# Moving the rotary half-swap adds of the dilated branch from GpSimd to VectorE, with a separate GpSimd step for the key scaling

A Trainium2 kernel in raw Bass, reviewed for correctness before it was run.

## The reference

~~~python
import math
import jax, jax.numpy as jnp
from jax import lax
import numpy as np
D_MODEL = 1024
BATCH = 1
SEQ = 256
DEPTH = 2
RMS_EPS = 1e-6
ROPE_THETA = 10000.0
ATTN_Q_BLOCK = 128
MLA_HEADS = 4
MLA_NOPE_DIM = 128
MLA_ROPE_DIM = 64
MLA_V_DIM = 128
MLA_QK_DIM = MLA_NOPE_DIM + MLA_ROPE_DIM
MLA_Q_RANK = 384
MLA_KV_RANK = 256
MLA_WIDTH = MLA_HEADS * MLA_V_DIM
DN_HEADS = 4
DN_HEAD_DIM = 128
DN_WIDTH = DN_HEADS * DN_HEAD_DIM
DN_CONV = 4
DN_CHUNK = 64
DIL_WINDOWS = (128, 512, 2048)
DIL_DILATIONS = (1, 4, 16)
DIL_GROUPS = 3
DIL_HEADS_PER_GROUP = 4
DIL_HEAD_DIM = 128
DIL_QKV_WIDTH = DIL_GROUPS * DIL_HEADS_PER_GROUP * DIL_HEAD_DIM
DIL_WIDTH = DIL_HEADS_PER_GROUP * DIL_HEAD_DIM
DIL_BLOCK = 128
N_BRANCHES = 3
BRANCH_WIDTH = 512
IN_SPLITS = (MLA_Q_RANK, MLA_KV_RANK + MLA_ROPE_DIM, MLA_WIDTH,
             3 * DN_WIDTH, DN_HEADS, DN_HEADS, DN_WIDTH,
             3 * DIL_QKV_WIDTH, DIL_WIDTH,
             N_BRANCHES * D_MODEL)
IN_WIDTH = (MLA_Q_RANK + MLA_KV_RANK + MLA_ROPE_DIM + MLA_WIDTH
            + 3 * DN_WIDTH + 2 * DN_HEADS + DN_WIDTH
            + 3 * DIL_QKV_WIDTH + DIL_WIDTH + N_BRANCHES * D_MODEL)
kernel_name = "hybrid_mla_gdn_dilated_gated_merge"
def rms_norm(x, g):
    xf = x.astype(jnp.float32)
    y = xf * lax.rsqrt(jnp.mean(xf * xf, axis=-1, keepdims=True) + RMS_EPS)
    return (y * g.astype(jnp.float32)).astype(x.dtype)
def l2_normalize(x):
    return x * lax.rsqrt(jnp.sum(x * x, axis=-1, keepdims=True) + 1e-6)
def rope_tables(positions, dim):
    inv_freq = 1.0 / (ROPE_THETA ** (jnp.arange(0, dim, 2, dtype=jnp.float32) / dim))
    ang = positions.astype(jnp.float32)[..., None] * inv_freq
    return jnp.cos(ang), jnp.sin(ang)
def apply_rope(x, cos, sin):
    half = x.shape[-1] // 2
    xf = x.astype(jnp.float32)
    x1, x2 = xf[..., :half], xf[..., half:]
    c, s = cos[:, :, None, :], sin[:, :, None, :]
    return jnp.concatenate([x1 * c - x2 * s, x2 * c + x1 * s], axis=-1).astype(x.dtype)
def split_last(t, sizes):
    cuts, acc = [], 0
    for size in sizes[:-1]:
        acc += size
        cuts.append(acc)
    return jnp.split(t, cuts, axis=-1)
def causal_depthwise_conv(x, w):
    k = w.shape[0]
    return lax.conv_general_dilated(
        x, w[:, None, :].astype(x.dtype), window_strides=(1,), padding=[(k - 1, 0)],
        dimension_numbers=('NWC', 'WIO', 'NWC'), feature_group_count=x.shape[-1])
def causal_block_attention(q, k, v, scale):
    B, S, H, dk = q.shape
    dv = v.shape[-1]
    nb = S // ATTN_Q_BLOCK
    q_blocks = jnp.moveaxis(q.reshape(B, nb, ATTN_Q_BLOCK, H, dk), 1, 0)
    k_pos = jnp.arange(S)
    def one_block(args):
        q_blk, blk = args
        s = jnp.einsum('bqhd,bkhd->bhqk', q_blk, k, preferred_element_type=jnp.float32) * scale
        q_pos = blk * ATTN_Q_BLOCK + jnp.arange(ATTN_Q_BLOCK)
        s = jnp.where(k_pos[None, :] <= q_pos[:, None], s, -jnp.inf)
        p = jax.nn.softmax(s, axis=-1)
        return jnp.einsum('bhqk,bkhd->bqhd', p.astype(v.dtype), v)
    o = lax.map(one_block, (q_blocks, jnp.arange(nb)))
    return jnp.moveaxis(o, 0, 1).reshape(B, S, H, dv)
def mla_branch(q_lat, kv_lat, cos, sin, q_a_norm_g, w_q_b, kv_a_norm_g, w_kv_b, q_norm_g, k_norm_g):
    B, S, _ = q_lat.shape
    q = jnp.einsum('bsr,re->bse', rms_norm(q_lat, q_a_norm_g), w_q_b).reshape(B, S, MLA_HEADS, MLA_QK_DIM)
    c_kv, k_pe = kv_lat[..., :MLA_KV_RANK], kv_lat[..., MLA_KV_RANK:]
    kv = jnp.einsum('bsr,re->bse', rms_norm(c_kv, kv_a_norm_g), w_kv_b).reshape(B, S, MLA_HEADS, MLA_NOPE_DIM + MLA_V_DIM)
    k_nope, v = kv[..., :MLA_NOPE_DIM], kv[..., MLA_NOPE_DIM:]
    q_nope = rms_norm(q[..., :MLA_NOPE_DIM], q_norm_g[:MLA_NOPE_DIM])
    q_pe = apply_rope(rms_norm(q[..., MLA_NOPE_DIM:], q_norm_g[MLA_NOPE_DIM:]), cos, sin)
    k_nope = rms_norm(k_nope, k_norm_g[:MLA_NOPE_DIM])
    k_pe = apply_rope(rms_norm(k_pe, k_norm_g[MLA_NOPE_DIM:])[:, :, None, :], cos, sin)
    q_full = jnp.concatenate([q_nope, q_pe], axis=-1)
    k_full = jnp.concatenate([k_nope, jnp.broadcast_to(k_pe, (B, S, MLA_HEADS, MLA_ROPE_DIM))], axis=-1)
    o = causal_block_attention(q_full, k_full, v, MLA_QK_DIM ** -0.5)
    return o.reshape(B, S, MLA_WIDTH)
def chunk_gated_delta_rule(q, k, v, g, beta):
    B, S, H, dk = q.shape
    dv = v.shape[-1]
    C = DN_CHUNK
    N = S // C
    def chunks(t):
        t = jnp.moveaxis(t, 2, 1)
        return t.reshape(B, H, N, C, *t.shape[3:])
    q, k, v, g, beta = (chunks(t) for t in (q, k, v, g, beta))
    gc = jnp.cumsum(g, axis=-1)
    idx = jnp.arange(C)
    incl = idx[:, None] >= idx[None, :]
    strict = idx[:, None] > idx[None, :]
    decay = jnp.exp(jnp.where(incl, gc[..., :, None] - gc[..., None, :], -jnp.inf))
    k_beta = k * beta[..., None]
    lower = jnp.where(strict, jnp.einsum('bhncd,bhnmd->bhncm', k_beta, k) * decay, 0.0)
    rhs = jnp.concatenate([v * beta[..., None], k_beta * jnp.exp(gc)[..., None]], axis=-1)
    sol = lax.linalg.triangular_solve(lower + jnp.eye(C, dtype=lower.dtype), rhs, left_side=True, lower=True)
    u, w = sol[..., :dv], sol[..., dv:]
    qk = jnp.einsum('bhncd,bhnmd->bhncm', q, k) * decay
    def step(state, inp):
        q_i, k_i, u_i, w_i, gc_i, qk_i = inp
        v_new = u_i - jnp.einsum('bhcd,bhde->bhce', w_i, state)
        o_i = (jnp.einsum('bhcd,bhde->bhce', q_i * jnp.exp(gc_i)[..., None], state)
               + jnp.einsum('bhcm,bhme->bhce', qk_i, v_new))
        g_last = gc_i[..., -1:]
        state = (state * jnp.exp(g_last)[..., None]
                 + jnp.einsum('bhcd,bhce->bhde', k_i * jnp.exp(g_last - gc_i)[..., None], v_new))
        return state, o_i
    xs = tuple(jnp.moveaxis(t, 2, 0) for t in (q, k, u, w, gc, qk))
    state0 = jnp.zeros((B, H, dk, dv), jnp.float32)
    _, o = lax.scan(step, state0, xs)
    o = jnp.moveaxis(o, 0, 2).reshape(B, H, S, dv)
    return jnp.moveaxis(o, 1, 2)
def gated_deltanet_branch(qkv, a, b, conv_w, a_log, dt_bias, out_norm_g):
    B, S, _ = qkv.shape
    mixed = jax.nn.silu(causal_depthwise_conv(qkv, conv_w)).astype(jnp.float32)
    q, k, v = jnp.split(mixed, 3, axis=-1)
    q = l2_normalize(q.reshape(B, S, DN_HEADS, DN_HEAD_DIM)) * (DN_HEAD_DIM ** -0.5)
    k = l2_normalize(k.reshape(B, S, DN_HEADS, DN_HEAD_DIM))
    v = v.reshape(B, S, DN_HEADS, DN_HEAD_DIM)
    beta = jax.nn.sigmoid(b.astype(jnp.float32))
    g = -jnp.exp(a_log.astype(jnp.float32)) * jax.nn.softplus(a.astype(jnp.float32) + dt_bias.astype(jnp.float32))
    o = chunk_gated_delta_rule(q, k, v, g, beta)
    return rms_norm(o, out_norm_g).astype(qkv.dtype).reshape(B, S, DN_WIDTH)
def dilated_window_attention(q, k, v, window, dilation):
    B, S, H, hd = q.shape
    reach = window // dilation
    L = S // dilation
    nb = -(-L // DIL_BLOCK)
    Lp = nb * DIL_BLOCK
    def to_blocks(t):
        t = jnp.swapaxes(t.reshape(B, L, dilation, H, hd), 1, 2)
        t = jnp.pad(t, ((0, 0), (0, 0), (0, Lp - L), (0, 0), (0, 0)))
        return t.reshape(B, dilation, nb, DIL_BLOCK, H, hd)
    def with_previous(t):
        prev = jnp.pad(t[:, :, :-1], ((0, 0), (0, 0), (1, 0), (0, 0), (0, 0), (0, 0)))
        return jnp.concatenate([prev, t], axis=3)
    qb = to_blocks(q)
    kb = with_previous(to_blocks(k))
    vb = with_previous(to_blocks(v))
    s = jnp.einsum('bgnqhd,bgnkhd->bgnhqk', qb, kb, preferred_element_type=jnp.float32) * (hd ** -0.5)
    qi = jnp.arange(DIL_BLOCK)[:, None]
    kc = jnp.arange(2 * DIL_BLOCK)[None, :]
    dist = DIL_BLOCK + qi - kc
    band = (dist >= 0) & (dist <= reach)
    has_prev = (jnp.arange(nb) > 0)[:, None, None] | (kc >= DIL_BLOCK)[None]
    valid = band[None] & has_prev
    s = jnp.where(valid[:, None], s, -jnp.inf)
    m = jnp.max(s, axis=-1, keepdims=True)
    e = jnp.exp(s - m)
    den = jnp.sum(e, axis=-1)
    o = jnp.einsum('bgnhqk,bgnkhd->bgnqhd', e, vb.astype(jnp.float32)) / jnp.swapaxes(den, -1, -2)[..., None]
    lse = jnp.swapaxes(m[..., 0] + jnp.log(den), -1, -2)
    def from_blocks(t):
        t = t.reshape(B, dilation, Lp, *t.shape[4:])[:, :, :L]
        return jnp.swapaxes(t, 1, 2).reshape(B, S, *t.shape[3:])
    return from_blocks(o), from_blocks(lse)
def dilated_branch(qkv, cos, sin, q_norm_g, k_norm_g):
    B, S, _ = qkv.shape
    n_heads = DIL_GROUPS * DIL_HEADS_PER_GROUP
    q, k, v = (t.reshape(B, S, n_heads, DIL_HEAD_DIM) for t in jnp.split(qkv, 3, axis=-1))
    q = apply_rope(rms_norm(q, q_norm_g), cos, sin)
    k = apply_rope(rms_norm(k, k_norm_g), cos, sin)
    grp = (B, S, DIL_GROUPS, DIL_HEADS_PER_GROUP, DIL_HEAD_DIM)
    q, k, v = q.reshape(grp), k.reshape(grp), v.reshape(grp)
    outs, lses = [], []
    for gi in range(DIL_GROUPS):
        o_g, lse_g = dilated_window_attention(q[:, :, gi], k[:, :, gi], v[:, :, gi], DIL_WINDOWS[gi], DIL_DILATIONS[gi])
        outs.append(o_g)
        lses.append(lse_g)
    wts = jax.nn.softmax(jnp.stack(lses, axis=0), axis=0)
    o = jnp.sum(wts[..., None] * jnp.stack(outs, axis=0), axis=0)
    return o.reshape(B, S, DIL_WIDTH).astype(qkv.dtype)
def hybrid_layer(x, cos_r, sin_r, cos_h, sin_h, norm_g, w_in, mla_q_a_norm_g, mla_w_q_b,
                 mla_kv_a_norm_g, mla_w_kv_b, mla_q_norm_g, mla_k_norm_g, dn_conv_w, dn_a_log,
                 dn_dt_bias, dn_out_norm_g, dil_q_norm_g, dil_k_norm_g, w_branch, w_out):
    B, S, _ = x.shape
    h = rms_norm(x, norm_g)
    proj = jnp.einsum('bsd,de->bse', h, w_in)
    (q_lat, kv_lat, z_a, dn_qkv, dn_a, dn_b, z_b, dil_qkv, z_c, gate_logits) = split_last(proj, IN_SPLITS)
    y_a = mla_branch(q_lat, kv_lat, cos_r, sin_r, mla_q_a_norm_g, mla_w_q_b, mla_kv_a_norm_g,
                     mla_w_kv_b, mla_q_norm_g, mla_k_norm_g)
    y_b = gated_deltanet_branch(dn_qkv, dn_a, dn_b, dn_conv_w, dn_a_log, dn_dt_bias, dn_out_norm_g)
    y_c = dilated_branch(dil_qkv, cos_h, sin_h, dil_q_norm_g, dil_k_norm_g)
    ys = jnp.stack([y_a * jax.nn.silu(z_a), y_b * jax.nn.silu(z_b), y_c * jax.nn.silu(z_c)], axis=2)
    branch_out = jnp.einsum('bsnc,ncd->bsnd', ys, w_branch)
    gates = jax.nn.sigmoid(gate_logits.reshape(B, S, N_BRANCHES, D_MODEL))
    mixed = jnp.sum(gates * branch_out, axis=2)
    return x + jnp.einsum('bsd,de->bse', mixed, w_out)
def setup_inputs(seed: int = 0) -> dict:
    key = jax.random.key(seed)
    ks = jax.random.split(key, 24)
    f32 = jnp.float32
    def normal(k, shape, fan_in):
        return jax.random.normal(k, shape, f32) * (fan_in ** -0.5)
    def gain(k, shape):
        return 1.0 + 0.02 * jax.random.normal(k, shape, f32)
    x = jax.random.normal(ks[0], (BATCH, SEQ, D_MODEL), f32)
    offsets = jax.random.randint(ks[1], (BATCH, 1), 0, 1024, dtype=jnp.int32)
    positions = jnp.arange(SEQ, dtype=jnp.int32)[None, :] + offsets
    dt = jnp.exp(jax.random.uniform(ks[14], (DEPTH, DN_HEADS), f32, math.log(1e-3), math.log(1e-1)))
    return {
        "x": x,
        "positions": positions,
        "norm_g": gain(ks[2], (DEPTH, D_MODEL)),
        "w_in": normal(ks[3], (DEPTH, D_MODEL, IN_WIDTH), D_MODEL),
        "mla_q_a_norm_g": gain(ks[4], (DEPTH, MLA_Q_RANK)),
        "mla_w_q_b": normal(ks[5], (DEPTH, MLA_Q_RANK, MLA_HEADS * MLA_QK_DIM), MLA_Q_RANK),
        "mla_kv_a_norm_g": gain(ks[6], (DEPTH, MLA_KV_RANK)),
        "mla_w_kv_b": normal(ks[7], (DEPTH, MLA_KV_RANK, MLA_HEADS * (MLA_NOPE_DIM + MLA_V_DIM)), MLA_KV_RANK),
        "mla_q_norm_g": gain(ks[8], (DEPTH, MLA_QK_DIM)),
        "mla_k_norm_g": gain(ks[9], (DEPTH, MLA_QK_DIM)),
        "dn_conv_w": normal(ks[10], (DEPTH, DN_CONV, 3 * DN_WIDTH), DN_CONV),
        "dn_a_log": jnp.log(jax.random.uniform(ks[11], (DEPTH, DN_HEADS), f32, 1.0, 16.0)),
        "dn_dt_bias": dt + jnp.log(-jnp.expm1(-dt)),
        "dn_out_norm_g": gain(ks[12], (DEPTH, DN_HEAD_DIM)),
        "dil_q_norm_g": gain(ks[13], (DEPTH, DIL_HEAD_DIM)),
        "dil_k_norm_g": gain(ks[15], (DEPTH, DIL_HEAD_DIM)),
        "w_branch": normal(ks[16], (DEPTH, N_BRANCHES, BRANCH_WIDTH, D_MODEL), BRANCH_WIDTH),
        "w_out": normal(ks[17], (DEPTH, D_MODEL, D_MODEL), D_MODEL),
    }
def reference(x, positions, norm_g, w_in, mla_q_a_norm_g, mla_w_q_b, mla_kv_a_norm_g, mla_w_kv_b,
              mla_q_norm_g, mla_k_norm_g, dn_conv_w, dn_a_log, dn_dt_bias, dn_out_norm_g,
              dil_q_norm_g, dil_k_norm_g, w_branch, w_out):
    cos_r, sin_r = rope_tables(positions, MLA_ROPE_DIM)
    cos_h, sin_h = rope_tables(positions, DIL_HEAD_DIM)
    for layer in range(DEPTH):
        x = hybrid_layer(x, cos_r, sin_r, cos_h, sin_h, norm_g[layer], w_in[layer],
                         mla_q_a_norm_g[layer], mla_w_q_b[layer], mla_kv_a_norm_g[layer],
                         mla_w_kv_b[layer], mla_q_norm_g[layer], mla_k_norm_g[layer],
                         dn_conv_w[layer], dn_a_log[layer], dn_dt_bias[layer], dn_out_norm_g[layer],
                         dil_q_norm_g[layer], dil_k_norm_g[layer], w_branch[layer], w_out[layer])
    return x
_drawn_inputs = setup_inputs
def setup_inputs(seed=0):
    import zlib
    import numpy as np
    out = dict(_drawn_inputs(seed))
    spreads = {}
    factors = {'norm_g': 3.564,
     'mla_q_a_norm_g': 8.0,
     'mla_kv_a_norm_g': 8.0,
     'mla_q_norm_g': 8.0,
     'mla_k_norm_g': 8.0,
     'dn_out_norm_g': 6.846,
     'dil_q_norm_g': 8.0,
     'dil_k_norm_g': 8.0}
    for name, (base, spread) in spreads.items():
        noise = np.random.default_rng([zlib.crc32(name.encode()), seed]).standard_normal(out[name].shape)
        drawn = base * np.exp(spread * noise) if base else spread * noise
        out[name] = __import__('jax').numpy.asarray(drawn.astype(out[name].dtype))
    for name, factor in factors.items():
        out[name] = (out[name] * factor).astype(out[name].dtype)
    return out
~~~

## The kernel before

This version passed the check below.

Parts that the change does not touch are left out, as marked.

~~~python
from contextlib import ExitStack
import numpy as np
import concourse.bass as bass
from concourse import mybir
ALU = mybir.AluOpType
ACT = mybir.ActivationFunctionType
AX = mybir.AxisListType
F32 = mybir.dt.float32
F32R = mybir.dt.float32r
I32 = mybir.dt.int32
P = 128
NT = 2
S = NT * P
D = 1024
KC = D // P
H = 4
HD = 128
W = H * HD
CH = 64
DEPTH = 2
EPS = 1e-6
NEG = -1e30
Q_RANK, KV_RANK, ROPE = 384, 256, 64
QK = HD + ROPE
CONV = 4
GROUPS = 3
DILATIONS = (1, 4, 16)
BRANCHES = 3
LEVELS = (1, 2, 4, 8, 16, 32)
PIECES = 2
WARM = (3, 2)
SMALL = 600
TABLES_BEHIND = 4, 14
# ... lines 34 to 38 left out
IN_WIDTH = _at
A, B, C = 0, 1, 2
TWO_PI = 2.0 * np.pi
TWO_PI_PARTS = [6.28125]
TWO_PI_PARTS.append(float((np.float32(TWO_PI - 6.28125).view(np.uint32) & np.uint32(0xFFFFE000)).view(np.float32)))
TWO_PI_PARTS.append(float(np.float32(TWO_PI - sum(TWO_PI_PARTS))))
PI_BELOW = float(np.nextafter(np.float32(np.pi), np.float32(0)))
ROUND = 1.5 * 2.0 ** 23
# ... lines 47 to 62 left out
UNITS = unit_list()
NU = len(UNITS)
PIECES_ALL = DEPTH * NU * PIECES
RAW, SPLIT = 4, 5
# ... lines 67 to 71 left out
def step_table():
# ... lines 73 to 80 left out
    put(9, ("q_rope", 0), ("q_rope", 1), ("dn_fT", 0, 1))
    put(10, ("tr", "mqn", 0), ("tr", "mqn", 1))
    put(11, ("tr", "mqp", 0), ("tr", "mqp", 1), ("tr", "mkp", 0), ("dn_th", 0), ("dn_silu", 0))
    put(12, ("k_sq", 0), ("k_sq", 1), ("k_rs",), ("dn_bT", 0, 0), ("dn_bT", 0, 1), ("dn_ss", 0))
    put(13, ("k_norm",), ("dn_bE", 0, 0), ("dn_bE", 0, 1))
    put(14, ("tr", "mkn", 0), ("tr", "mkn", 1), ("dn_fT", 1, 0))
    put(15, *scores("m", 0), ("dn_fT", 1, 1), *scores("m", 1))
    put(16, ("pT", "m", 0, 0), ("tr", "q", 0), ("tr", "q", 1), ("dn_th", 1), ("dn_silu", 1))
    put(17, ("pT", "m", 1, 0), ("pv", "m", 0, 0), ("tr", "qg", 0), ("tr", "qg", 1))
    put(18, ("pv", "m", 1, 1), ("dn_bT", 1, 0), ("dn_bT", 1, 1), ("dn_ss", 1), ("m_out",), ("d_tables",))
    put(19, ("dn_bE", 1, 0))
    put(20, ("dn_bE", 1, 1))
    put(20, ("dn_fT", 2, 0))
    put(21, ("tr", "k", 1), ("dn_fT", 2, 1), ("tr", "k", 0))
    put(22, ("dn_th", 2), ("dn_silu", 2), ("dn_row",))
    put(23, ("dn_decay",), ("dn_bT", 2, 0), ("dn_bT", 2, 1))
    put(24, ("dn_kk",))
    put(25, ("dn_qk",), ("dn_M", 0))
    for s in range(len(LEVELS)):
        put(26 + 2 * s, ("dn_X", s))
        put(27 + 2 * s, *([("dn_M", s + 1)] if s < len(LEVELS) - 1 else [("dn_kd",)]), *([("dn_T1",)] if s == 0 else []), ("dn_TX", s))
    put(38, ("dn_u", 0), ("dn_u", 1))
    put(39, ("dn_w",))
    put(40, ("dn_ds", 0))
    put(41, ("dn_ws", 1), ("dn_dec", 1))
    put(42, ("dn_ds", 1))
    put(43, ("dn_ws", 2), ("dn_dec", 2))
    put(44, ("dn_ds", 2))
    put(45, ("dn_ws", 3))
    put(46, ("dn_o", 0), ("dn_o", 1), ("dn_on",))
    for g in range(GROUPS):
        b = 20 + 6 * g
        put(b, ("d_rs", g, 0), ("d_rope", g, 0))
        put(b + 2, ("tr", "dq", 2 * g), ("tr", "dq", 2 * g + 1), ("d_rs", g, 1), ("d_rope", g, 1))
        put(b + 4, ("tr", "dk", 2 * g), ("tr", "dk", 2 * g + 1))
        put(b + 5, *scores(g, 0))
        put(b + 6, *scores(g, 1))
        put(b + 6, ("pT", g, 0, 0))
        put(b + 7, ("pv", g, 0, 0), ("pT", g, 1, 0))
        put(b + 8, ("pv", g, 1, 0), ("pT", g, 1, 1))
        put(b + 9, ("pv", g, 1, 1))
    put(39, ("d_c0",), ("d_c1",))
    put(40, ("d_sum",))
    put(41, ("d_out",))
    put(42, ("yT", C, 0), ("yT", C, 1))
    put(49, ("b_out",))
    put(50, ("yT", B, 0), ("yT", B, 1))
    put(54, ("mT", 0), ("mT", 1))
    return st
def middle_table():
    return {4: [("latT", 0), ("latT", 1), ("latT", 2)], 18: [("pv", "m", 1, 0), ("pT", "m", 1, 1)], 19: [("yT", A, 0), ("yT", A, 1)], 56: [("mT", 2), ("mT", 3)]}
def scores(a, t):
    return [("sc", a, t, j) for j in range(t + 1)] + [("soft", a, t)]
def whole(u):
    return UNITS[u][0] in ("qb", "kvb", "branch")
# ... lines 136 to 160 left out
ORDER = build_order()
# ... lines 162 to 198 left out
TURN, TURNS = {}, [0] * 8
# ... lines 200 to 203 left out
RAW_AT, RAW_TOTAL = [], [0] * RAW
# ... lines 205 to 207 left out
COUNT, PLACE = {}, {}
# ... lines 209 to 213 left out
ENDS = sum(ends(_u, PIECES - 1) for _u in range(NU))
GATES = [u[1] for u in UNITS if u[0] == "gate" and u[2] == 0]
# ... lines 216 to 222 left out
TAB_COLS = _at
TAB_FIRST, TAB_SECOND = TAB["tri"][0], TAB["not_tri"][0]
# ... lines 225 to 228 left out
GAIN_COLS = _at
ROWS_CONV, ROWS_NORM = CONV * 3 * H, KC
PRM_NORM, PRM_LAT = ROWS_CONV, ROWS_CONV + ROWS_NORM
PRM_ROWS = PRM_LAT + Q_RANK // P + KV_RANK // P
# ... lines 233 to 261 left out
def hybrid_trunk(nc, x, positions, norm_g, w_in, mla_q_a_norm_g, mla_w_q_b, mla_kv_a_norm_g, mla_w_kv_b,
                 mla_q_norm_g, mla_k_norm_g, dn_conv_w, dn_a_log, dn_dt_bias, dn_out_norm_g,
                 dil_q_norm_g, dil_k_norm_g, w_branch, w_out, tables, out):
    with ExitStack() as ctx:
        def sb(name, cols, dt=F32, rows=P):
            return ctx.enter_context(nc.sbuf_tensor(name, [rows, cols], dt))
        def sem(name):
            return ctx.enter_context(nc.semaphore(name))
# ... lines 270 to 287 left out
        def dnbuf(i):
            return v3(dn[:, i * NT * W:(i + 1) * NT * W], NT)
        def heads(ap):
            return ap.rearrange("p (h d) -> p h d", h=H)
        def chunked(i, j):
# ... lines 293 to 324 left out
        PT = v3(atb(1024), 2)
# ... lines 326 to 385 left out
        def over_heads(ap):
            return ap.unsqueeze(1).broadcast_to([P, H, ap.shape[-1]])
        def per_head(ap, n=HD, h=H):
            return ap.unsqueeze(2).broadcast_to([P, h, n])
        ps = [ctx.enter_context(nc.psum_tensor(f"bank{b}", [P, 512], F32)) for b in range(8)]
# ... lines 391 to 400 left out
        OPEN = 1
# ... lines 402 to 462 left out
        def _(sp):
            sp.dma_start(tab[:, 0:TAB_FIRST], tables[:, 0:TAB_FIRST]).then_inc(start["tab_first"], 16)
            sp.dma_start(xs[:, :, 0:D // 2], x_rows[:, :, 0:D // 2]).then_inc(start["x_loaded0"], 16)
            for layer in range(DEPTH):
                for u in range(NU):
# ... lines 468 to 482 left out
                    if u == 1:
                        if layer > 0:
                            sp.wait_ge(*after("gpsimd", ("d_tables",), layer - 1))
                        for name, src in (("a_log", dn_a_log), ("dt", dn_dt_bias), ("mk", mla_k_norm_g), ("mq", mla_q_norm_g),
                                          ("dq", dil_q_norm_g), ("dk", dil_k_norm_g), (f"dn{layer}", dn_out_norm_g)):
                            v = src[layer]
                            sp.dma_start(gains(name), v.unsqueeze(0).broadcast_to([P, v.shape[0]])).then_inc(gains_loaded, 16)
            for i in range(2):
                for t in range(NT):
# ... lines 492 to 496 left out
        def _(pe):
# ... lines 498 to 559 left out
            def yT_step(step, layer):
                _, n, jp = step
                pe.wait_ge(*after("vector", {A: ("m_out",), B: ("b_out",), C: ("d_out",)}[n], layer))
                four(step, layer, square(z, jp))
            def latT(step, layer):
# ... lines 565 to 567 left out
                b = banks(step)[0]
                for c in range(2 * j, min(2 * j + 2, 5)):
                    for t in range(NT):
                        last = tr(ps[b][:, (c % 2) * S + t * P:(c % 2) * S + (t + 1) * P], lat[:, t, c * P:(c + 1) * P], ident)
                last.then_inc(bank_full[b], 1)
            def tr_step(step, layer):
                _, what, i = step
                t = i % 2
                if what == "mkp":
                    pe.wait_ge(*after("gpsimd", ("kpe",), layer))
                    pe.wait_ge(*free(step, layer))
                    for tt in range(NT):
                        last = tr(ps[7][:, tt * P:(tt + 1) * P], lat[:, tt, Q_RANK + KV_RANK + ROPE - P:], ident)
                    last.then_inc(bank_full[7], 1)
                    return
                if what in ("q", "qg", "k"):
                    wait_taken(step, layer, ("dn_bT", int(what == "k"), t))
                else:
                    pe.wait_ge(*{
                             "mqn": lambda: after("vector", ("q_rope", t), layer), "mqp": lambda: after("gpsimd", ("q_rope", t), layer),
                             "mkn": lambda: after("vector", ("k_norm",), layer),
                             "dq": lambda: after("gpsimd", ("d_rope", i // 2, 0), layer),
                             "dk": lambda: after("gpsimd", ("d_rope", i // 2, 1), layer)}[what]())
                src = {"q": lambda h: hd(qn, t, h), "qg": lambda h: hd(qg, t, h), "k": lambda h: hd(kn, t, h),
                       "mqn": lambda h: mq[:, t, h * QK:h * QK + HD], "mqp": lambda h: mq[:, t, (h + 1) * QK - P:(h + 1) * QK],
                       "mkn": lambda h: kv[:, t, h * 2 * HD:h * 2 * HD + HD],
                       "dq": lambda h: hd(gate, t, h), "dk": lambda h: hd(gate, t, h)}[what]
                four(step, layer, lambda o, h: tr(o, src(h), ident))
            def sc(step, layer):
                _, a, t, j = step
                nk = (t + 1) * P
                if t == 0:
                    wait_taken(step, layer, *((("tr", "mkn", 1), ("tr", "mkp", 0)) if a == "m" else (("tr", "dk", 2 * a + 1),)))
                pe.wait_ge(*free(step, layer))
                b = banks(step)[0]
                tok = slice(t * P, (t + 1) * P)
                for n, h in enumerate(range(H) if t == 0 else (2 * j, 2 * j + 1)):
                    o = ps[b][:, n * nk:(n + 1) * nk]
                    if a == "m":
                        mm(o, mqnT[:, h, tok], mknT[:, h, 0:nk], start=True, stop=False)
                        last = mm(o, mqpT[:, h, tok], mkpT[:, 0:nk], start=False, stop=True)
                    else:
                        last = mm(o, dqT[:, h, tok], dkT[:, h, 0:nk], start=True, stop=True)
                last.then_inc(bank_full[b], 1)
            def pT(step, layer):
                _, a, t, j = step
                pe.wait_ge(*after("scalar", ("soft", a, t), layer))
                def one(o, n):
                    h, k = (n, 0) if t == 0 else (2 * j + n // 2, n % 2)
                    return tr(o, Sc[t][:, h, k * P:(k + 1) * P], ident)
                four(step, layer, one)
            def pv(step, layer):
# ... lines 620 to 664 left out
            def dn_kk(step, layer):
                wait_taken(step, layer, ("tr", "k", 0), ("tr", "k", 1))
                blocks(step, layer, 0, lambda o, t, h, c, r: mm(o, chunk_of(kT, t, h, c), chunk_of(kT, t, h, c), start=True, stop=True))
            def dn_qk(step, layer):
                wait_taken(step, layer, ("tr", "k", 0), ("tr", "k", 1), ("tr", "q", 0), ("tr", "q", 1))
                blocks(step, layer, 0, lambda o, t, h, c, r: mm(o, chunk_of(kT, t, h, c), chunk_of(qT, t, h, c), start=True, stop=True))
            def dn_X(step, layer):
# ... lines 672 to 720 left out
            def dn_ws(step, layer):
# ... lines 722 to 728 left out
                four(step, layer, lambda o, h: mm(o, hd(wT, t, h), states[c][:, h * P:(h + 1) * P], start=True, stop=True))
            def dn_o(step, layer):
                t = step[1]
                wait_taken(step, layer, ("dn_ws", 2 * t + 1), ("tr", "qg", t), ("dn_qk",))
                if layer == t == 0:
                    pe.wait_ge(start["zeros"], 1)
# ... lines 735 to 769 left out
        def _(act):
# ... lines 771 to 780 left out
                act.wait_ge(raw_loaded[q % RAW], 16 * RAW_AT[q])
                if q >= SPLIT:
                    act.wait_ge(*used(q - SPLIT))
                av(view(w_hi, q % SPLIT, k1 - k0, n), view(raw, q % RAW, k1 - k0, n), ACT.Copy).then_inc(hi_done, 1)
            def evict(step, layer):
                u = step[1]
                what, i, hf, nk, n = UNITS[u]
                if what == "out":
                    return
                if what == "latkv":
                    act.wait_ge(*after("gpsimd", ("norm",), layer))
                elif what == "dn" and i == 2:
                    act.wait_ge(*full(("dn_fT", 0, 1), layer))
                elif what in ("qb", "kvb") and i == 0:
                    act.wait_ge(*after("gpsimd", ("lat_norm",), layer))
                    if what == "kvb":
                        act.wait_ge(*after("scalar", ("q_sq", 1), layer))
                elif what == "dil" and i % 3 < 2:
                    if i == 0:
                        act.wait_ge(*full(("tr", "mkp", 0), layer))
                    else:
                        act.wait_ge(*after("gpsimd", ("d_rope", (i - 1) // 3, 0) if i % 3 == 1 else ("d_rope", i // 3 - 1, 1), layer))
                elif what == "z" and i != A:
                    act.wait_ge(*full(("yT", {C: A, B: C}[i], 1), layer))
                elif what == "gate":
                    if i == GATES[0]:
                        for e in ("gpsimd", "vector"):
                            act.wait_ge(*after(e, ("q_rope", 1), layer))
                        act.wait_ge(*after("gpsimd", ("kpe",), layer))
                    else:
                        b = unit_of("branch", GATES[GATES.index(i) - 1])
                        act.wait_ge(*(block_taken(b, layer) if UNITS[b][1] // 2 == A else after("gpsimd", evict_step(b), layer)))
                    if i == GATES[1]:
                        act.wait_ge(*full(("tr", "dk", 2 * GROUPS - 1), layer))
                for t in range(NT):
                    if what == "dil" and i % 3 == 2 and t == 0:
                        if i > 2:
                            act.wait_ge(*full(("pv", i // 3 - 1, 1, 0), layer))
                        else:
                            act.wait_ge(*full(("pv", "m", 1, 0), layer))
                            act.wait_ge(*after("vector", ("m_out",), layer))
                    act.wait_ge(*full(bank_unit(u, t), layer))
                    o = ps[t][:, 0:n]
# ... lines 824 to 840 left out
                    if what == "dil" and i % 3 < 2:
                        if t == 0 and i > 2:
                            act.wait_ge(*after("gpsimd", ("d_rs", i // 3 - 1, i % 3), layer))
                        for h in range(H):
                            c = slice(h * HD, (h + 1) * HD)
# ... lines 846 to 966 left out
            def pv(step, layer):
                if step[1] != "m" and step[2] == step[3]:
                    b = 4
                    act.wait_ge(*full(("pv", step[1], step[2], 0), layer))
                    act.copy(og[step[1]][:, step[2], :], ps[b][:, :]).then_inc(bank_free[b], 1)
            def soft(step, layer):
                _, a, t = step
                n = 0 if a == "m" else 1 + a
# ... lines 975 to 1005 left out
        def _(dve):
# ... lines 1007 to 1019 left out
            def evict(step, layer):
                u = step[1]
                what, i, hf, nk, n = UNITS[u]
                if what == "z":
                    for t in range(NT):
                        dve.wait_ge(z_tanh[t], layer * BRANCHES + (A, C, B).index(i) + 1)
                        stt(z[:, t, :], z[:, t, :], 1.0, ps[t][:, 0:n], ALU.add, ALU.mult).then_inc(bank_free[t], 1)
                elif what == "branch":
                    dve.wait_ge(*block_taken(unit_of("gate", i), layer))
                    if i // 2 == A and i % 2 == 0:
                        dve.wait_ge(*after("scalar", ("norm",), layer))
                    for t in range(NT):
                        dve.wait_ge(*full(bank_unit(u, t), layer))
                        dst = mixed[:, t, (i % 2) * n:(i % 2 + 1) * n] if i // 2 == A else gate[:, t, :]
                        stt(dst, gate[:, t, :], 1.0, ps[t][:, 0:n], ALU.add, ALU.mult).then_inc(bank_free[t], 1)
                elif what == "out":
                    for t in range(NT):
                        dve.wait_ge(*full(bank_unit(u, t), layer))
                        c = slice(i * n, (i + 1) * n)
                        tt(xs[:, t, c], xs[:, t, c], ps[t][:, 0:n], ALU.add).then_inc(bank_free[t], 1)
            def split_lo(step, layer, k0, dst, scale, n=2):
                b = banks(step)[0]
# ... lines 1042 to 1060 left out
            def dn_g1(step, layer):
                dve.wait_ge(*after("scalar", ("dn_g0",), layer))
                own_next(stt(rl, a1, 0.0, lnp, ALU.max, ALU.add), layer)
                ts(beta, bt, 0.5, 0.5, ALU.mult, ALU.add)
                stt(g_, rl, -1.0, ea.unsqueeze(1).broadcast_to([P, NT, H]), ALU.mult, ALU.mult).then_inc(part("vector", step), 1)
            def dn_gc(step, layer):
                dve.wait_ge(*full(step, layer))
# ... lines 1068 to 1079 left out
            def dn_row(step, layer):
# ... lines 1081 to 1083 left out
                dve.wait_ge(*taken(step, layer))
                stt(flat_heads(d_Dt), flat_heads(d_Dt), 0.0, over_blocks(const("not_tri")), ALU.min, ALU.add).then_inc(part("vector", step), 1)
            def dn_fT(step, layer):
                _, i, j = step
# ... lines 1088 to 1102 left out
            def dn_silu(step, layer):
                i = step[1]
                dve.wait_ge(*after("scalar", ("dn_th", i), layer))
                stt(conv, th, 1.0, conv, ALU.add, ALU.mult).then_inc(part("vector", step), 1)
            def dn_bT(step, layer):
                _, i, t = step
                if i == 2:
                    b = banks(step)[0]
                    dve.wait_ge(*full(step, layer))
                    tt(heads(vb[:, t, :]), heads(ps[b][:, :]), per_head(beta[:, t, :]), ALU.mult).then_inc(bank_free[b], 1)
            def dn_bE(step, layer):
                _, i, t = step
# ... lines 1115 to 1117 left out
                if i == 1 and t == 0:
                    dve.wait_ge(*full(("tr", "qg", 1), layer))
                dve.wait_ge(*full(("dn_bT", i, t), layer))
                o = heads(ps[b][:, :])
# ... lines 1122 to 1157 left out
            def dn_ds(step, layer):
# ... lines 1159 to 1163 left out
                else:
                    dve.wait_ge(*after("gpsimd", ("dn_dec", c), layer))
                    tt(states[c + 1], states[c + 1], ps[b][:, :], ALU.add).then_inc(bank_free[b], 1)
            def dn_o(step, layer):
                t = step[1]
                dve.wait_ge(*after("gpsimd", step, layer))
                nc.vector.tensor_reduce(oss[:, t, :], heads(o_sq[:, t, :]), AX.X, ALU.add).then_inc(part("vector", step), 1)
            def b_out(step, layer):
                dve.wait_ge(*after("gpsimd", ("dn_on",), layer))
                dve.wait_ge(*block_taken(unit_of("z", B), layer))
                for t in range(NT):
# ... lines 1175 to 1191 left out
            def sc(step, layer):
# ... lines 1193 to 1201 left out
                tt(Sc[t][:, hs, :], ps[b][:, :].rearrange("p (h k) -> p h k", k=nk), m.unsqueeze(1).broadcast_to([P, n, nk]), ALU.add)\
                    .then_inc(bank_free[b], 1)
            def soft(step, layer):
                _, a, t = step
                n = 0 if a == "m" else 1 + a
                dve.wait_ge(*taken(("sc", a, t, t), layer))
                own_next(nc.vector.tensor_reduce(mx[:, n, t, :], Sc[t], AX.X, ALU.max), layer)
                if a == "m":
                    ts(nmx[:, n, t, :], mx[:, n, t, :], -QK ** -0.5, None, ALU.mult).then_inc(part("vector", step), 1)
                else:
                    dve.wait_ge(*after("gpsimd", ("d_rs", a, 0), layer))
                    stt(nmx[:, n, t, :], mx[:, n, t, :], -1.0, d_root[d_slot(3 * a)][:, t, :], ALU.mult, ALU.mult)\
                        .then_inc(part("vector", step), 1)
            def pv(step, layer):
                _, a, t, j = step
                if a != "m" or j != t:
                    return
                dve.wait_ge(*after("scalar", ("soft", a, t), layer))
                own_next(nc.vector.reciprocal(mr[:, t, :], den[:, 0, t, :]), layer)
                own_next(ts(mr[:, t, :], mr[:, t, :], hrstd[:, t:t + 1], None, ALU.mult), layer)
                dve.wait_ge(*full(("pv", a, t, 0), layer))
                tt(heads(m_o[t]), heads(ps[4][:, :]), per_head(mr[:, t, :]), ALU.mult).then_inc(bank_free[4], 1)
            def m_out(step, layer):
                dve.wait_ge(*taken(("pv", "m", 1, 0), layer))
                dve.wait_ge(*block_taken(unit_of("z", A), layer))
                for t in range(NT):
                    last = tt(z[:, t, :], z[:, t, :], m_o[t], ALU.mult)
                last.then_inc(part("vector", step), 1)
            def d_rope(step, layer):
                _, g, k = step
                name = "dq" if k == 0 else "dk"
                if g == 0 and k == 0:
                    dve.wait_ge(*after("gpsimd", ("d_tables",), layer))
                else:
                    dve.wait_ge(*full(("tr", "dq", 2 * g + 1) if k else ("tr", "dk", 2 * g - 1), layer))
                dve.wait_ge(*block_taken(unit_of("dil", 3 * g + k) if g + k > 0 else unit_of("branch", GATES[0]), layer))
                s4 = stg.rearrange("p t (h d) -> p t h d", h=H)
                g4 = gate.rearrange("p t (h d) -> p t h d", h=H)
                tt(g4, s4, rg[name][0].unsqueeze(2).broadcast_to([P, NT, H, HD]), ALU.mult)
                tt(s4, s4, rg[name][1].unsqueeze(2).broadcast_to([P, NT, H, HD]), ALU.mult).then_inc(part("vector", step), 1)
            n3 = nmx.rearrange("p a t h -> p a (t h)")[:, 1:, :]
            d3 = den.rearrange("p a t h -> p a (t h)")[:, 1:, :]
            c3 = cexp.rearrange("p a t h -> p a (t h)")
            e3 = cden.rearrange("p a t h -> p a (t h)")
            def row(v):
                return v.rearrange("p t h -> p (t h)")
            def d_c0(step, layer):
                dve.wait_ge(*after("scalar", ("soft", 2, 1), layer))
                own_next(tt(row(cmax), n3[:, 0, :], n3[:, 1, :], ALU.min), layer)
                own_next(tt(row(cmax), row(cmax), n3[:, 2, :], ALU.min), layer)
                tt(c3, row(cmax).unsqueeze(1).broadcast_to([P, GROUPS, NT * H]), n3, ALU.subtract).then_inc(part("vector", step), 1)
            def d_c1(step, layer):
                dve.wait_ge(*after("scalar", ("d_c0",), layer))
                own_next(tt(e3, c3, d3, ALU.mult), layer)
                own_next(tt(row(csum), e3[:, 0, :], e3[:, 1, :], ALU.add), layer)
                own_next(tt(row(csum), row(csum), e3[:, 2, :], ALU.add), layer)
                own_next(nc.vector.reciprocal(row(csum), row(csum)), layer)
                own_next(tt(csum, csum, hrstd.unsqueeze(2).broadcast_to([P, NT, H]), ALU.mult), layer)
                tt(c3, c3, row(csum).unsqueeze(1).broadcast_to([P, GROUPS, NT * H]), ALU.mult).then_inc(part("vector", step), 1)
            def d_sum(step, layer):
                dve.wait_ge(*after("vector", ("d_c1",), layer))
                dve.wait_ge(*taken(("pv", 1, 1, 0), layer))
                for a in range(2):
                    o = og[a].rearrange("p t (h d) -> p (t h) d", h=H)
                    last = tt(o, o, per_head(c3[:, a, :], h=NT * H), ALU.mult)
                own_next(last, layer)
                tt(og[0], og[0], og[1], ALU.add).then_inc(part("vector", step), 1)
            def d_out(step, layer):
                dve.wait_ge(*after("vector", ("d_sum",), layer))
                dve.wait_ge(*after("gpsimd", step, layer))
                own_next(tt(og[0], og[0], og[2], ALU.add), layer)
                dve.wait_ge(*block_taken(unit_of("z", C), layer))
                tt(z, z, og[0], ALU.mult).then_inc(part("vector", step), 1)
# ... lines 1275 to 1302 left out
            next_start(ts(cosines, cosines, 0.5 * np.pi, None, ALU.add))
            ts(angle, angle, PI_BELOW, -PI_BELOW, ALU.min, ALU.max).then_inc(start["angles"], 1)
            rotations = ORDER.index((0, ("unit", 3, 0)))
            for layer, step in ORDER[:rotations]:
# ... lines 1307 to 1320 left out
        def _(pool):
# ... lines 1322 to 1327 left out
            def own_next(ins, layer):
                seen["gpsimd"] += 1
                ins.then_inc(own["gpsimd"], 1)
                pool.wait_ge(own["gpsimd"], seen["gpsimd"])
            def inverse_root(dst, src, scale, layer):
                own_next(nc.gpsimd.tensor_scalar(dst, src, scale, EPS, ALU.mult, ALU.add), layer)
                return tc(dst, dst, "power", ALU.pow)
            def evict(step, layer):
                u = step[1]
                what, i, hf, nk, n = UNITS[u]
                for t in range(NT):
                    pool.wait_ge(*taken(bank_unit(u, t), layer))
                    m = mixed[:, t, (i % 2) * n:(i % 2 + 1) * n]
                    last = tt(m, m, gate[:, t, :], ALU.add)
                last.then_inc(part("gpsimd", step), 1)
            def norm(step, layer):
                pool.wait_ge(*after("scalar", step, layer))
                own_next(inverse_root(rstd, ss_x, 1.0 / D, layer), layer)
                tc(hrstd, rstd, "half", ALU.mult).then_inc(part("gpsimd", step), 1)
# ... lines 1347 to 1353 left out
            def m_tables(step, layer):
                pool.wait_ge(gains_loaded, (layer + 1) * (7 * 16))
                pool.wait_ge(start["rot_ready"], 1)
                tables_of(("mq", "mk"), step, layer)
            def d_tables(step, layer):
                pool.wait_ge(*after("vector", ("m_out",), layer))
                pool.wait_ge(*full(("pv", "m", 1, 0), layer))
                tables_of(("dq", "dk"), step, layer)
            def lat_norm(step, layer):
                pool.wait_ge(*after("scalar", step, layer))
                own_next(tc(lrs, lss, "eps", ALU.add), layer)
                tc(lrs, lrs, "power", ALU.pow).then_inc(part("gpsimd", step), 1)
# ... lines 1366 to 1374 left out
            def kpe(step, layer):
                pool.wait_ge(*after("gpsimd", ("lat_norm",), layer))
                for t in range(NT):
                    v = lat[:, t, Q_RANK + KV_RANK:].unsqueeze(1)
                    last = rotate(v, "mk", 1, per_head(lrs[:, t, 2:3], ROPE, 1), t, layer)
                last.then_inc(part("gpsimd", step), 1)
            def q_rs(step, layer):
                for i in range(2):
                    pool.wait_ge(*after("scalar", ("q_sq", i), layer))
                inverse_root(hrs[:, :, 0:H], hss[:, :, 0:H], 1.0 / HD, layer)
                inverse_root(hrs[:, :, H:2 * H], hss[:, :, H:2 * H], 1.0 / ROPE, layer).then_inc(part("gpsimd", step), 1)
            def q_rope(step, layer):
                t = step[1]
                pool.wait_ge(*after("gpsimd", ("q_rs",), layer))
                pool.wait_ge(*after("gpsimd", ("kpe",), layer))
                v = mq[:, t, :].rearrange("p (h d) -> p h d", h=H)[:, :, HD:QK]
                rotate(v, "mq", H, per_head(hrs[:, t, H:2 * H], ROPE), t, layer).then_inc(part("gpsimd", step), 1)
            def k_rs(step, layer):
                for i in range(2):
                    pool.wait_ge(*after("scalar", ("k_sq", i), layer))
                inverse_root(hrs[:, :, 2 * H:3 * H], hss[:, :, 2 * H:3 * H], 1.0 / HD, layer).then_inc(part("gpsimd", step), 1)
            def dn_gc(step, layer):
                pool.wait_ge(*after("scalar", step, layer))
                tt(begc, beta, egc, ALU.mult).then_inc(part("gpsimd", step), 1)
            def dn_ss(step, layer):
                i = step[1]
                pool.wait_ge(*after("scalar", step, layer))
                r = (rq, rk)[i]
                own_next(tc(r, ssd[i], "eps", ALU.add), layer)
                own_next(tc(r, r, "power", ALU.pow), layer)
                if i == 0:
                    own_next(tc(rq, rq, "q_scale", ALU.mult), layer)
                    pool.wait_ge(*after("scalar", ("dn_gc",), layer))
                    last = tt(rqg, rq, egc, ALU.mult)
                else:
# ... lines 1410 to 1412 left out
            def dn_M(step, layer):
                s = step[1]
                if layer == s == 0:
                    pool.wait_ge(start["tab_loaded"], 16)
                pool.wait_ge(*(taken(("dn_kk",), layer) if s == 0 else full(("dn_X", s - 1), layer)))
                tt(d_Us.rearrange("p t h c -> p (t h) c"), d_U.rearrange("p t h c -> p (t h) c"),
                   const(f"levelT{LEVELS[s]}").unsqueeze(1).broadcast_to([P, NT * H, CH]), ALU.mult).then_inc(part("gpsimd", step), 1)
            def dn_dec(step, layer):
                c = step[1]
                pool.wait_ge(*taken(("dn_ds", c - 1), layer))
                e = eS[:, c // 2, (c % 2) * H:(c % 2 + 1) * H]
                tt(heads(states[c + 1]), heads(states[c]), per_head(e), ALU.mult).then_inc(part("gpsimd", step), 1)
            def dn_o(step, layer):
                t = step[1]
                pool.wait_ge(*taken(step, layer))
                tt(o_sq[:, t, :], o_sb[:, t, :], o_sb[:, t, :], ALU.mult).then_inc(part("gpsimd", step), 1)
            def dn_on(step, layer):
                pool.wait_ge(*after("vector", ("dn_o", 1), layer))
                own_next(inverse_root(ors, oss, 1.0 / HD, layer), layer)
                o = o_sb.rearrange("p t (h d) -> p (t h) d", h=H)
                tt(o, o, gains(f"dn{layer}").unsqueeze(1).broadcast_to([P, NT * H, HD]), ALU.mult)
                tt(ors, ors, hrstd.unsqueeze(2).broadcast_to([P, NT, H]), ALU.mult).then_inc(part("gpsimd", step), 1)
            def d_rs(step, layer):
                _, g, k = step
                i = 3 * g + k
                pool.wait_ge(*block_taken(unit_of("dil", i), layer))
                if g > 0:
                    pool.wait_ge(*(after("gpsimd", ("d_rope", g - 1, 1), layer) if k else after("scalar", ("soft", max(g - 2, 0), 1), layer)))
                ss, r = d_part[d_slot(i)], d_root[d_slot(i)]
                if k == 0:
                    own_next(tc(r, ss, "eps_hd", ALU.add), layer)
                    last = tc(r, r, "power", ALU.pow)
                else:
                    last = inverse_root(r, ss, 1.0 / HD, layer)
                last.then_inc(part("gpsimd", step), 1)
            def d_rope(step, layer):
                _, g, k = step
                pool.wait_ge(*after("vector", step, layer))
                n = HD // 2
                x = gate.rearrange("p t (h d) -> p (t h) d", h=H)
                v = stg.rearrange("p t (h d) -> p (t h) d", h=H)
                tt(x[:, :, 0:n], x[:, :, 0:n], v[:, :, n:HD], ALU.add)
                last = tt(x[:, :, n:HD], x[:, :, n:HD], v[:, :, 0:n], ALU.add)
                if k == 1:
                    own_next(last, layer)
                    for t in range(NT):
                        last = tt(heads(gate[:, t, :]), heads(gate[:, t, :]), per_head(d_root[2][:, t, :]), ALU.mult)
                last.then_inc(part("gpsimd", step), 1)
            def d_out(step, layer):
                pool.wait_ge(*after("vector", ("d_c1",), layer))
                pool.wait_ge(*taken(("pv", 2, 1, 0), layer))
                o = og[2].rearrange("p t (h d) -> p (t h) d", h=H)
                tt(o, o, per_head(cexp[:, 2].rearrange("p t h -> p (t h)"), h=NT * H), ALU.mult).then_inc(part("gpsimd", step), 1)
            parts = {"evict_branch": evict, "norm": norm, "m_tables": m_tables, "d_tables": d_tables, "lat_norm": lat_norm, "kpe": kpe,
                     "q_rs": q_rs, "q_rope": q_rope, "k_rs": k_rs, "dn_gc": dn_gc,
                     "dn_ss": dn_ss, "dn_M": dn_M,
                     "dn_dec": dn_dec, "dn_o": dn_o, "dn_on": dn_on, "d_rs": d_rs, "d_rope": d_rope, "d_out": d_out}
            for s in (*bank_free, *bank_full):
                pool.sem_inc(s, OPEN)
            nc.gpsimd.memset(heads(qgT[:, 0, :])[:, :, 0:CH], 0.0).then_inc(start["zeros"], 1)
            pool.wait_ge(start["tab_first"], 16)
            for layer, step in ORDER:
                if step[0] in parts:
                    parts[step[0]](step, layer)
def kernel(**inputs):
    import concourse.bacc as bacc
    from concourse.bass_utils import run_bass_kernel_spmd
    names = ["x", "positions", "norm_g", "w_in", "mla_q_a_norm_g", "mla_w_q_b", "mla_kv_a_norm_g", "mla_w_kv_b",
             "mla_q_norm_g", "mla_k_norm_g", "dn_conv_w", "dn_a_log", "dn_dt_bias", "dn_out_norm_g",
             "dil_q_norm_g", "dil_k_norm_g", "w_branch", "w_out"]
    nc = bacc.Bacc("TRN2", target_bir_lowering=False, num_devices=1)
    arrays = {name: np.ascontiguousarray(inputs[name]) for name in names}
    arrays["tables"] = shape_tables()
    args = [nc.dram_tensor(f"in_{name}", a.shape, mybir.dt.from_np(a.dtype), kind="ExternalInput").ap() for name, a in arrays.items()]
    args.append(nc.dram_tensor("out", arrays["x"].shape, F32, kind="ExternalOutput").ap())
    hybrid_trunk(nc, *args)
    r = run_bass_kernel_spmd(nc, [{f"in_{name}": a for name, a in arrays.items()}], core_ids=[0])
    return r.results[0]["out"]
~~~

## The change

The rotary embedding of the dilated heads was split: VectorE made the cosine and sine products, and GpSimd added the swapped halves and scaled the keys. The new version finishes the rotation on VectorE, so queries go straight to the TensorE transpose and the staging buffer is free sooner for ScalarE. GpSimd keeps only the per-head scaling of the keys by their inverse root, as a new step `("d_scale", g)`. The waits of TensorE, ScalarE and GpSimd are pointed at the new producers.

~~~diff
--- before.py
+++ after.py
@@ -110,9 +110,9 @@
     put(46, ("dn_o", 0), ("dn_o", 1), ("dn_on",))
     for g in range(GROUPS):
         b = 20 + 6 * g
         put(b, ("d_rs", g, 0), ("d_rope", g, 0))
-        put(b + 2, ("tr", "dq", 2 * g), ("tr", "dq", 2 * g + 1), ("d_rs", g, 1), ("d_rope", g, 1))
+        put(b + 2, ("tr", "dq", 2 * g), ("tr", "dq", 2 * g + 1), ("d_rs", g, 1), ("d_rope", g, 1), ("d_scale", g))
         put(b + 4, ("tr", "dk", 2 * g), ("tr", "dk", 2 * g + 1))
         put(b + 5, *scores(g, 0))
         put(b + 6, *scores(g, 1))
         put(b + 6, ("pT", g, 0, 0))
@@ -585,10 +585,10 @@
                 else:
                     pe.wait_ge(*{
                              "mqn": lambda: after("vector", ("q_rope", t), layer), "mqp": lambda: after("gpsimd", ("q_rope", t), layer),
                              "mkn": lambda: after("vector", ("k_norm",), layer),
-                             "dq": lambda: after("gpsimd", ("d_rope", i // 2, 0), layer),
-                             "dk": lambda: after("gpsimd", ("d_rope", i // 2, 1), layer)}[what]())
+                             "dq": lambda: after("vector", ("d_rope", i // 2, 0), layer),
+                             "dk": lambda: after("gpsimd", ("d_scale", i // 2), layer)}[what]())
                 src = {"q": lambda h: hd(qn, t, h), "qg": lambda h: hd(qg, t, h), "k": lambda h: hd(kn, t, h),
                        "mqn": lambda h: mq[:, t, h * QK:h * QK + HD], "mqp": lambda h: mq[:, t, (h + 1) * QK - P:(h + 1) * QK],
                        "mkn": lambda h: kv[:, t, h * 2 * HD:h * 2 * HD + HD],
                        "dq": lambda h: hd(gate, t, h), "dk": lambda h: hd(gate, t, h)}[what]
@@ -798,9 +798,9 @@
                 elif what == "dil" and i % 3 < 2:
                     if i == 0:
                         act.wait_ge(*full(("tr", "mkp", 0), layer))
                     else:
-                        act.wait_ge(*after("gpsimd", ("d_rope", (i - 1) // 3, 0) if i % 3 == 1 else ("d_rope", i // 3 - 1, 1), layer))
+                        act.wait_ge(*after("vector", ("d_rope", (i - 1) // 3, 0) if i % 3 == 1 else ("d_rope", i // 3 - 1, 1), layer))
                 elif what == "z" and i != A:
                     act.wait_ge(*full(("yT", {C: A, B: C}[i], 1), layer))
                 elif what == "gate":
                     if i == GATES[0]:
@@ -1237,9 +1237,13 @@
                 dve.wait_ge(*block_taken(unit_of("dil", 3 * g + k) if g + k > 0 else unit_of("branch", GATES[0]), layer))
                 s4 = stg.rearrange("p t (h d) -> p t h d", h=H)
                 g4 = gate.rearrange("p t (h d) -> p t h d", h=H)
                 tt(g4, s4, rg[name][0].unsqueeze(2).broadcast_to([P, NT, H, HD]), ALU.mult)
-                tt(s4, s4, rg[name][1].unsqueeze(2).broadcast_to([P, NT, H, HD]), ALU.mult).then_inc(part("vector", step), 1)
+                own_next(tt(s4, s4, rg[name][1].unsqueeze(2).broadcast_to([P, NT, H, HD]), ALU.mult), layer)
+                n = HD // 2
+                x, v = (b.rearrange("p t (h d) -> p (t h) d", h=H) for b in (gate, stg))
+                tt(x[:, :, 0:n], x[:, :, 0:n], v[:, :, n:HD], ALU.add)
+                tt(x[:, :, n:HD], x[:, :, n:HD], v[:, :, 0:n], ALU.add).then_inc(part("vector", step), 1)
             n3 = nmx.rearrange("p a t h -> p a (t h)")[:, 1:, :]
             d3 = den.rearrange("p a t h -> p a (t h)")[:, 1:, :]
             c3 = cexp.rearrange("p a t h -> p a (t h)")
             e3 = cden.rearrange("p a t h -> p a (t h)")
@@ -1436,28 +1440,20 @@
                 _, g, k = step
                 i = 3 * g + k
                 pool.wait_ge(*block_taken(unit_of("dil", i), layer))
                 if g > 0:
-                    pool.wait_ge(*(after("gpsimd", ("d_rope", g - 1, 1), layer) if k else after("scalar", ("soft", max(g - 2, 0), 1), layer)))
+                    pool.wait_ge(*(after("gpsimd", ("d_scale", g - 1), layer) if k else after("scalar", ("soft", max(g - 2, 0), 1), layer)))
                 ss, r = d_part[d_slot(i)], d_root[d_slot(i)]
                 if k == 0:
                     own_next(tc(r, ss, "eps_hd", ALU.add), layer)
                     last = tc(r, r, "power", ALU.pow)
                 else:
                     last = inverse_root(r, ss, 1.0 / HD, layer)
                 last.then_inc(part("gpsimd", step), 1)
-            def d_rope(step, layer):
-                _, g, k = step
-                pool.wait_ge(*after("vector", step, layer))
-                n = HD // 2
-                x = gate.rearrange("p t (h d) -> p (t h) d", h=H)
-                v = stg.rearrange("p t (h d) -> p (t h) d", h=H)
-                tt(x[:, :, 0:n], x[:, :, 0:n], v[:, :, n:HD], ALU.add)
-                last = tt(x[:, :, n:HD], x[:, :, n:HD], v[:, :, 0:n], ALU.add)
-                if k == 1:
-                    own_next(last, layer)
-                    for t in range(NT):
-                        last = tt(heads(gate[:, t, :]), heads(gate[:, t, :]), per_head(d_root[2][:, t, :]), ALU.mult)
+            def d_scale(step, layer):
+                pool.wait_ge(*after("vector", ("d_rope", step[1], 1), layer))
+                for t in range(NT):
+                    last = tt(heads(gate[:, t, :]), heads(gate[:, t, :]), per_head(d_root[2][:, t, :]), ALU.mult)
                 last.then_inc(part("gpsimd", step), 1)
             def d_out(step, layer):
                 pool.wait_ge(*after("vector", ("d_c1",), layer))
                 pool.wait_ge(*taken(("pv", 2, 1, 0), layer))
@@ -1465,9 +1461,9 @@
                 tt(o, o, per_head(cexp[:, 2].rearrange("p t h -> p (t h)"), h=NT * H), ALU.mult).then_inc(part("gpsimd", step), 1)
             parts = {"evict_branch": evict, "norm": norm, "m_tables": m_tables, "d_tables": d_tables, "lat_norm": lat_norm, "kpe": kpe,
                      "q_rs": q_rs, "q_rope": q_rope, "k_rs": k_rs, "dn_gc": dn_gc,
                      "dn_ss": dn_ss, "dn_M": dn_M,
-                     "dn_dec": dn_dec, "dn_o": dn_o, "dn_on": dn_on, "d_rs": d_rs, "d_rope": d_rope, "d_out": d_out}
+                     "dn_dec": dn_dec, "dn_o": dn_o, "dn_on": dn_on, "d_rs": d_rs, "d_scale": d_scale, "d_out": d_out}
             for s in (*bank_free, *bank_full):
                 pool.sem_inc(s, OPEN)
             nc.gpsimd.memset(heads(qgT[:, 0, :])[:, :, 0:CH], 0.0).then_inc(start["zeros"], 1)
             pool.wait_ge(start["tab_first"], 16)
~~~

## The check

The check is the build for the chip, then a run in the instruction-level simulator with its race detector on. The run must end, and the outputs must be finite and agree with the reference within bounds. The ways it can end:

A. it passes
B. a data race: two accesses to the same memory (SBUF, PSUM or DRAM) that nothing orders, a PSUM bank conflict among them
C. a semaphore race: a wait that different increments can meet, or an increment or clear that is not ordered with a wait and can change what the wait sees
D. deadlock or hang: instructions wait on each other for ever, whether the build finds the cycle, the simulator stops, or the run times out
E. NaN or inf turns up in an output or on the way
F. wrong values: finite, but they differ from the reference by more than the check allows
G. a read of memory that was never written or still holds another tile's data, or an access out of bounds
H. the build refuses the kernel: no space, an operand or instruction that the hardware rules do not allow, or a check of the builder such as low-precision accumulation
I. the chip stops the program with an error

## The review, before the run

**Riskiest place: `d_root[2]` between `d_rs(g, 1)` and `d_scale(g)` on GpSimd.**
- The writer is `last = inverse_root(r, ss, 1.0 / HD, layer)`. Inside it only the first instruction goes through `own_next`. The final `tc(dst, dst, "power", ALU.pow)` just increments `part("gpsimd", step)`.
- The reader is `tt(heads(gate...), heads(gate...), per_head(d_root[2][:, t, :]), ALU.mult)` in `d_scale`.
- The only wait before that read is `pool.wait_ge(*after("vector", ("d_rope", step[1], 1), layer))`.

In the old code the scaling stood behind `own_next(last, layer)` on the two GpSimd adds. That wait covered the adds, and also every earlier GpSimd instruction, including the power that fills `d_root[2]`. The adds moved away and the wait went with them.

An indirect order was looked for.
- Vector `d_rope(g, 1)` waits for `full(("tr", "dq", 2 * g + 1))` and `block_taken(unit_of("dil", 3 * g + 1))`.
- The transpose now waits on vector `d_rope(g, 0)`.
- The block is released by ScalarE, whose visible waits are on vector `d_rope(g, 0)`, on the full bank and, for g > 0, on `d_rs` of the previous group.
- None of these follows `d_rs(g, 1)`. That step and vector `d_rope(g, 1)` both start from the same block release.
- In the `put(b + 2, ...)` call `d_rs`, `d_rope` and `d_scale` are adjacent, so no other GpSimd step with an own wait is listed between them.
- The gap occurs for g = 0, 1, 2 in both layers, six times.

Program order alone is doubtful as a substitute. The Trainium skill's "GPSIMD Engine Reference" says completion gates only those who wait on the semaphore and does not hold back the next Pool instruction. Its measured hazard concerns different cores, whereas this access keeps its partitions.

The kernel itself treats same-engine read-after-write as needing a wait. `q_rope` waits on GpSimd's own `q_rs`, `kpe` on `lat_norm`, and `dn_ss`, `norm` and `dn_on` use `own_next`. No visible GpSimd read-after-write in the passing version lacks such cover. Values would very likely be right in simulated time, and four 1024-element vector operations run meanwhile, but nothing orders the pair.

**Checked and found safe**
- `gate`, queries: VectorE writes, and TensorE waits on `after("vector", ("d_rope", i // 2, 0))`. `d_rope(g, 1)` overwrites only after `full(tr dq 2g+1)`.
- `gate`, keys: VectorE, then `d_scale` through the vector part, then `tr dk` through `after("gpsimd", ("d_scale", ...))`. `d_rope(g+1, 0)` waits for `full(tr dk 2g+1)`.
- `stg`: its last reader is now VectorE's second add, which carries the part increment. ScalarE's refill for i = 1, 3, 4, 6, 7 waits on that increment.
- Inside vector `d_rope`: `own_next` on the sine product precedes both adds. The cosine product before it completes in order, the same pattern as `d_sum`. The two adds write disjoint halves.
- `d_root[2]` reuse: `d_rs(g, 1)` for g > 0 waits on `d_scale(g - 1)`, so the overwrite is ordered.
- `d_part`: ScalarE's explicit wait on the previous `d_rs` remains. Layer 1's first key eviction follows `d_tables` through vector `d_rope(0, 0)`.
- Query roots: `soft` still waits explicitly on `d_rs(a, 0)`.
- Counts: vector `d_rope` increments six times per layer, as before. `d_scale` increments three times per layer, and six waits for `tr dk` use those counts.
- Deadlock: every wait on another step that the change adds or redirects points to an earlier ORDER entry, and no visible waiter on GpSimd `d_rope` is left. A hidden one would hang.
- Shapes and numerics: the add views are those GpSimd used, and the sums and the order of rotation and scaling are unchanged.

**Least trust:** the first read of `d_root[2]` in `d_scale`, where a wait on `after("gpsimd", ("d_rs", step[1], 1), layer)` is missing.

Chances: A 0.19, B 0.73, C 0.01, D 0.03, E 0.005, F 0.015, G 0.005, H 0.01, I 0.005.

Forecast: B

## The result

The version failed with a data race.

~~~text
RaceCondition: Single-core race (core 0)
READ(sm) without proper synchronization with prior op WRITE(sm) which is Pool instruction #58, but this READ is only synchronized with Pool instructions through #57.
Prior Instruction I-9013 :  PL TensorTensor wait:S[gpsimd_own]>=21 out=[dt.float32@sm_set+280:[[600, 128], [12, 2], [1, 4]]] in=[dt.float32@sm_set+280:[[600, 128], [12, 2], [1, 4]], dt.float32@tab_set+234:[[2030, 128], [0, 2], [0, 4]]] op=AluOpType.pow  update:S[gpsimd_d_rs]++1
Current Instruction I-9015 :  PL TensorTensor wait:S[vector_d_rope]>=2 out=[dt.float32@gate_set:[[1024, 128], [1, 512]]] in=[dt.float32@gate_set:[[1024, 128], [1, 512]], dt.float32@sm_set+280:[[600, 128], [1, 4], [0, 128]]] op=AluOpType.mult 
~~~

## The repair

A later version passed the same check. Against the failing version:

~~~diff
--- before.py
+++ after.py
@@ -1444,18 +1444,19 @@
                     pool.wait_ge(*(after("gpsimd", ("d_scale", g - 1), layer) if k else after("scalar", ("soft", max(g - 2, 0), 1), layer)))
                 ss, r = d_part[d_slot(i)], d_root[d_slot(i)]
                 if k == 0:
                     own_next(tc(r, ss, "eps_hd", ALU.add), layer)
                     last = tc(r, r, "power", ALU.pow)
                 else:
                     last = inverse_root(r, ss, 1.0 / HD, layer)
                 last.then_inc(part("gpsimd", step), 1)
             def d_scale(step, layer):
+                pool.wait_ge(*after("gpsimd", ("d_rs", step[1], 1), layer))
                 pool.wait_ge(*after("vector", ("d_rope", step[1], 1), layer))
                 for t in range(NT):
                     last = tt(heads(gate[:, t, :]), heads(gate[:, t, :]), per_head(d_root[2][:, t, :]), ALU.mult)
                 last.then_inc(part("gpsimd", step), 1)
             def d_out(step, layer):
                 pool.wait_ge(*after("vector", ("d_c1",), layer))
                 pool.wait_ge(*taken(("pv", 2, 1, 0), layer))
                 o = og[2].rearrange("p t (h d) -> p (t h) d", h=H)
                 tt(o, o, per_head(cexp[:, 2].rearrange("p t h -> p (t h)"), h=NT * H), ALU.mult).then_inc(part("gpsimd", step), 1)
~~~

## Why

**The fault.** The new GpSimd step `d_scale` reads a value that GpSimd itself wrote shortly before, without waiting for that write to complete. The value is `d_root[2]`, the inverse root of the key heads. It is written in `d_rs(g, 1)` by `last = inverse_root(r, ss, 1.0 / HD, layer)`. Inside that helper only the multiply-and-add goes through `own_next`. The closing `tc(dst, dst, "power", ALU.pow)` only increments `part("gpsimd", step)`.

The reader is `per_head(d_root[2][:, t, :])` in `d_scale`. The step's only wait is `pool.wait_ge(*after("vector", ("d_rope", step[1], 1), layer))`, which is about VectorE's work on `gate`.

**How the change opened it.** In the passing version the scaling followed two GpSimd adds and `own_next(last, layer)`. That call made GpSimd wait for the second add, which stands after the power in GpSimd's order. The checker counts synchronization as "Pool instructions through" a number, so that wait also covered the power. The change moved the adds to VectorE, and the self-wait left GpSimd with them. The operand from `d_rs` had never had a wait of its own in the scaling.

**The message.** The prior instruction is a `pow` that writes `sm_set+280` as `[12, 2], [1, 4]` and updates `gpsimd_d_rs`. That is NT × H values per partition, the end of a `d_rs` step. The current instruction is a `mult` on `gate_set`, 512 columns, that reads `sm_set+280` as `[1, 4], [0, 128]`. With no offset into `gate_set`, it is the t = 0 trip of the scaling.

It waits for `vector_d_rope>=2`. The step table lists `("d_rope", 0, 0)` and then `("d_rope", 0, 1)`, one increment each, so this is `d_scale(0)` in layer 0.

The power is Pool #58, and the read is synchronized only through #57. The power carries `S[gpsimd_own]>=21`, so #57 is most likely the multiply-and-add before it. VectorE's `d_rope(0, 1)` waits for nothing that follows the power. It starts from the same release of the key block as `d_rs(0, 1)` and from the query transposes. Its semaphore therefore brings no news of #58.

**The repair.** One line was added: `pool.wait_ge(*after("gpsimd", ("d_rs", step[1], 1), layer))`. The semaphore is incremented by the power itself, so the wait passes only once that write is complete. Both trips over t stand behind it. This is a real ordering edge and not a way of quieting the checker, and the version with it passed.

Nothing else differs between the two versions. The VectorE adds, the new waits of TensorE and ScalarE, and the `d_scale(g - 1)` wait in `d_rs` stand unchanged in the version that passed.

**Not settled.** The run stopped at one pair. By the code shown the gap recurs for each g in both layers, but no other trip was reported. No run shows what values the racing version would have produced. The message does not print Pool instruction #57, so what it is remains inferred; the code of `after`, `d_slot` and `build_order` is left out.

## On a chip

Harm on a chip is not shown. The Trainium skill's "GPSIMD Engine Reference" says completion does not hold back the next Pool instruction, but its measured stale reads concern partitions that a different core wrote, whereas here each core would read its own partitions. Nothing shown settles whether a core's own write has always landed before its next read.

## The review in hindsight

The review named the cause, the pair of instructions, the letter and the very wait that the repair adds. The deciding step was to ask what the removed `own_next(last, layer)` had covered besides the adds: "That wait covered the adds, and also every earlier GpSimd instruction, including the power that fills `d_root[2]`. The adds moved away and the wait went with them." It then looked for an indirect order through VectorE and found that `d_rs(g, 1)` and vector `d_rope(g, 1)` start from the same block release. It also declined to take program order on one engine as a substitute.

One side remark is wrong: "four 1024-element vector operations run meanwhile". Per partition the two products have 2 × 4 × 128 = 1024 elements, but the two adds cover 2 × 4 × 64 = 512 each. "Meanwhile" is also only likely, since nothing keeps GpSimd from reaching `d_rs` late. Neither point bears on the forecast.

## What to carry to other kernels

When work moves from one engine to another, list every earlier write that the removed waits covered, not only the write they were placed for. Then check each operand of the instructions that stay behind: off TensorE, each needs a wait that follows its own last writer, and even if that writer is on the same engine, a wait or an explicit drain is needed. A helper whose last instruction is only incremented and not waited for leaves that wait to whoever reads its result.
